# A change to a kernel

A Trainium2 kernel in raw Bass. Each change is traced through the code before it is run; then its result is given, and at the end why.

## The inputs

From the reference program:

~~~python
D_MODEL = 1024
BATCH = 1
SEQ = 256
DEPTH = 2
DEC_BATCH = 8
DEC_SEQ = 1
PAST_LEN = 1024
PAGE_SIZE = 128
BRANCH_W = D_MODEL // 2
HEAD_DIM = 64
ROPE_THETA = 500000.0
EPS = 1e-6
NEG = -1e30
FORCE = 1e9
Q_BLOCK = 128
HG_HEADS = 4
HG_K = BRANCH_W // HG_HEADS
HG_V = BRANCH_W // HG_HEADS
HG_CHUNK = 64
DSA_HEADS = BRANCH_W // HEAD_DIM
DSA_KV_HEADS = 2
IDX_HEADS = 8
IDX_DIM = 64
DSA_TOPK = 256
NSA_HEADS = BRANCH_W // HEAD_DIM
NSA_KV_HEADS = 2
CMP_BLOCK = 32
CMP_STRIDE = 16
CMP_HIDDEN = HEAD_DIM
SEL_BLOCK = 64
SEL_TOPN = 16
WINDOW = 512
DSA_KV_W = DSA_KV_HEADS * HEAD_DIM
NSA_KV_W = NSA_KV_HEADS * HEAD_DIM
IN_SPLITS = (
    HG_HEADS * HG_K, HG_HEADS * HG_K, HG_HEADS * HG_V, BRANCH_W,
    DSA_HEADS * HEAD_DIM, DSA_KV_W, DSA_KV_W, IDX_HEADS * IDX_DIM, IDX_DIM, IDX_HEADS, BRANCH_W,
    NSA_HEADS * HEAD_DIM, NSA_KV_W, NSA_KV_W, NSA_KV_W, NSA_KV_W, NSA_KV_W, NSA_KV_W, NSA_HEADS * 3, BRANCH_W,
    D_MODEL, D_MODEL, D_MODEL,
)
def setup_inputs(seed: int = 0) -> dict:
    key = jax.random.key(seed)
    ks = jax.random.split(key, 20)
    nrm = lambda k, shape, scale: scale * jax.random.normal(k, shape, jnp.float32)
    n_pages = PAST_LEN // PAGE_SIZE
    n_used = DEC_BATCH * n_pages
    n_phys = n_used + (n_used + 3) // 4
    page_table = jax.random.permutation(ks[2], n_phys)[:n_used].reshape(DEC_BATCH, n_pages).astype(jnp.int32)
    wc = min(WINDOW, PAST_LEN)
    return {
        'x_prompt': nrm(ks[0], (BATCH, SEQ, D_MODEL), 1.0),
        'x_sample': nrm(ks[1], (DEC_BATCH, DEC_SEQ, D_MODEL), 1.0),
        'cache_kv': nrm(ks[3], (DEPTH, n_phys, PAGE_SIZE, CACHE_W), 1.0),
        'page_table': page_table,
        'state_win': nrm(ks[4], (DEPTH, DEC_BATCH, wc, WIN_W), 1.0),
        'state_hgrn': nrm(ks[5], (DEPTH, DEC_BATCH, HG_HEADS, HG_K, HG_V), 0.3),
        'norm_g': 1.0 + nrm(ks[6], (DEPTH, D_MODEL), 0.02),
        'w_in': nrm(ks[7], (DEPTH, D_MODEL, IN_COLS), D_MODEL ** -0.5),
        'hgrn_lb_logits': nrm(ks[8], (DEPTH, HG_HEADS * HG_K), 0.5),
        'hgrn_onorm_g': 1.0 + nrm(ks[9], (DEPTH, HG_HEADS * HG_V), 0.02),
        'dsa_qk_norm_g': 1.0 + nrm(ks[10], (DEPTH, 2, HEAD_DIM), 0.02),
        'dsa_idx_k_norm_g': 1.0 + nrm(ks[11], (DEPTH, IDX_DIM), 0.02),
        'nsa_qk_norm_g': 1.0 + nrm(ks[12], (DEPTH, 4, HEAD_DIM), 0.02),
        'nsa_cmp_pe': nrm(ks[13], (DEPTH, 2, CMP_BLOCK, HEAD_DIM), 0.1),
        'nsa_cmp_w1': nrm(ks[14], (DEPTH, 2, CMP_BLOCK * HEAD_DIM, CMP_HIDDEN), (CMP_BLOCK * HEAD_DIM) ** -0.5),
        'nsa_cmp_b1': nrm(ks[15], (DEPTH, 2, CMP_HIDDEN), 0.01),
        'nsa_cmp_w2': nrm(ks[16], (DEPTH, 2, CMP_HIDDEN, HEAD_DIM), CMP_HIDDEN ** -0.5),
        'w_branch': nrm(ks[17], (DEPTH, 3, BRANCH_W, D_MODEL), BRANCH_W ** -0.5),
        'w_out': nrm(ks[18], (DEPTH, D_MODEL, D_MODEL), D_MODEL ** -0.5),
    }
def setup_inputs(seed=0):
    import zlib
    import numpy as np
    out = dict(_drawn_inputs(seed))
    spreads = {}
    factors = {'hgrn_onorm_g': 5.776,
     'dsa_qk_norm_g': 7.088,
     'dsa_idx_k_norm_g': 6.094,
     'nsa_qk_norm_g': 4.405,
     'nsa_cmp_pe': 5.228,
     'nsa_cmp_b1': 43.758}
    for name, (base, spread) in spreads.items():
        noise = np.random.default_rng([zlib.crc32(name.encode()), seed]).standard_normal(out[name].shape)
        drawn = base * np.exp(spread * noise) if base else spread * noise
        out[name] = jnp.asarray(drawn.astype(out[name].dtype))
    for name, factor in factors.items():
        out[name] = (out[name] * factor).astype(out[name].dtype)
    return out
~~~

## The kernel

This version passes the check below. Parts that the changes do not touch are left out, as marked.

~~~python
import numpy as np
import concourse.bass as bass
from concourse import mybir
from contextlib import ExitStack
F32 = mybir.dt.float32
I32 = mybir.dt.int32
ALU = mybir.AluOpType
ACT = mybir.ActivationFunctionType
AXX = mybir.AxisListType.X
D = 1024
LP = 256
NS = 8
LT = LP + NS
DEPTH = 2
PAST = 1024
# ... lines 16 to 18 left out
HD = 64
NH = 8
KD = D // 128
TOPK_P, TOPK_S = 64, 256
CB, CS = 32, 16
NCP = (LP - CB) // CS + 1
NCS = (PAST - CB) // CS + 1
SB = 64
NSEL = PAST // SB + 1
# ... lines 28 to 32 left out
ROWS = NS * NH
NU = NS * 4
ST = CS // 2
# ... lines 36 to 38 left out
NPAIR = NS // 2
# ... lines 40 to 76 left out
SQUARES = {GROUPS[n][0] + i: (b, i, n) for n, b in (("k", 0), ("dq", 1), ("nq", 0)) for i in range(GROUPS[n][1])}
# ... lines 78 to 98 left out
JOB_AT, LAST_JOB, NJOB = {}, {}, 0
# ... lines 100 to 219 left out
K_CMP, K_DSA, K_SEL, NKEY = 0, 2 * ST * 2 * NPB8, 2 * ST * 2 * NPB8 + PAGE, 2 * ST * 2 * NPB8 + 2 * PAGE
PAGE_PARTS = {"keys": (0, 128, NKEY), "vals": (128 * NKEY, 128, 256), "index": (128 * (NKEY + 256), HD, PAGE)}
NPAGE = 128 * (NKEY + 256) + HD * PAGE
def page_blocks(cache_kv):
    n = cache_kv.shape[1]
    cmp = cache_kv[..., 320:576].reshape(DEPTH, n, NPB8, ST, 2, 2, 2, HD)
    cmp = cmp.transpose(0, 1, 4, 7, 5, 3, 2, 6).reshape(DEPTH, n, 128, K_DSA)
# ... lines 227 to 239 left out
def hybrid_step(nc, x_cols, pages_kv, page_table, state_win, win_k, win_v, state_hgrn, weights, small_w, cmp_w1,
                const, gate_rows, y_cols, z_keys, z_vals, p_hgrn, s_win, s_hgrn):
    ctx = ExitStack()
    with ctx:
# ... lines 244 to 295 left out
        HVs, HK, od, dqk, FQ = at(11680, 128), at(11808, 128), at(11936, 128), at(12064, NS), at(12192, 4, ROWS)
# ... lines 297 to 313 left out
        S = at(14112, NS, 4, 128)
# ... lines 315 to 322 left out
        PT = (at(21280, 2, 512), at(16128, 2, 1024))
# ... lines 324 to 342 left out
        CV = at(25836, NS, 128)
        so = at(23312, 2, 512)
        o3 = at(26860, 4, 4, NS)
        PTc = at(26988, ROWS)
        sc4 = at(27052, 64)
        dr = at(27116, 64)
# ... lines 349 to 371 left out
        def K(name, rows=128):
            o, w = CONST[name]
            return cst[0:rows, o:o + w]
        ident, head_ones, ones = K("ident"), K("head_ones"), K("ones")
        lvl = K("levels").rearrange("p (l t) -> p l t", l=8).bitcast(I32)
        causal = K("causal")
        ps = ctx.enter_context(nc.psum_tensor("ps", [128, 8, 512], F32))
# ... lines 379 to 389 left out
            def mark(self, step):
                assert self.steps[self.done % len(self.steps)] == step, (step, self.steps, self.done)
                self.done += 1
                return 1
# ... lines 394 to 409 left out
        proj_ready, proj_free = sem("proj_ready"), sem("proj_free")
# ... lines 411 to 430 left out
        LV = list(range(9))
        hg_a = Steps("hg_a", ["gates", "ln"] + [f"e {i}" for i in LV] + ["far", "o", "kfT", "kd", "sfin", "od", "odT", "sq", "ln ss", "rs"])
        hg_v = Steps("hg_v", ["f", "d 0"] + sum([[f"d {i + 1}"] * (i < 8) + [f"m {i}"]
                     + ([f"a {i - 1}"] if i else ["a diag"]) * (i <= 7) for i in LV], []) + ["fq", "vd", "dqk", "sn 0", "sn 1"])
        hg_p = Steps("hg_p", ["a diag"] + [f"a {i}" for i in range(8)] + ["o", "kfT", "kd", "sfin", "qk", "od", "kv 0", "odT", "kv 1", "ss"])
# ... lines 436 to 451 left out
        dc_p = Steps("dc_p", ["w 0", "w 1", "w 2", "w 3", "new", "s cmp", "t cmp", "imp", "group imp", "PT", "oT"])
        dc_v = Steps("dc_v", [f"sum {p}" for p in range(NPAIR)] + ["s cmp", "n cmp", "imp", "drop", "masked", "new p", "scaled", "ev"])
        dc_a = Steps("dc_a", ["hb 0"] + sum([[f"hid {p}", f"c {p}", f"hb {p + 1}"] for p in range(NPAIR - 2)], [])
# ... lines 455 to 462 left out
        halves = (slice(0, HD), slice(HD, 128))
        HEADS = (0, 4, 1, 5, 2, 6, 3, 7)
        eight = [slice(32 * h, 32 * h + NS) for h in range(4)]
        all4 = slice(0, 96 + NS)
# ... lines 467 to 497 left out
        def page_numbers(engine, odd, seqs=range(NS)):
# ... lines 499 to 509 left out
        def load_keys(engine, l, u, odd, pages, sequences=(0, 1)):
# ... lines 511 to 529 left out
        def _(sp):
# ... lines 531 to 533 left out
            for l in range(DEPTH):
                l1 = bass.ds(l, 1)
                def send(name):
# ... lines 537 to 540 left out
                    if at_ >= NSLOT:
# ... lines 542 to 544 left out
                        elif old in SLAB_OF:
                            sp.wait_ge(proj_ready, l * NJOB + LAST_JOB[old])
# ... lines 547 to 629 left out
                sp.wait_ge(dc_p.sem, dc_p(l, "group imp"))
# ... lines 631 to 640 left out
        def _(pool):
# ... lines 642 to 646 left out
            for l in range(DEPTH):
# ... lines 648 to 660 left out
                pool.wait_ge(hg_a.sem, hg_a(l, "sfin"))
# ... lines 662 to 665 left out
                for u, h2 in enumerate(halves):
                    for kv, z in enumerate((Z_NCK, Z_NCV)):
                        for g, h in enumerate(halves):
# ... lines 669 to 711 left out
        def _(pe):
            mm = nc.tensor.matmul
            def keep_busy(bank, n):
                for _ in range(n):
                    mm(ps[:, bank, 0:LT], idle[:, 0:128], idle, start=True, stop=True)
# ... lines 717 to 723 left out
            for l in range(DEPTH):
                def project(name, only=None):
# ... lines 726 to 730 left out
                    for j, job in enumerate(jobs):
# ... lines 732 to 747 left out
                        pe.wait_ge(proj_free, l * NJOB + (n + 1))
# ... lines 749 to 754 left out
                        elif job[0] == "S":
                            heads = [slab_view(f"hi{i // 2}")[:, :, 128 * (i % 2):128 * (i % 2) + 128] for i in range(4)]
                            for k in range(KD):
                                for i in range(4):
                                    last = mm(ps[eight[i], n % 2, 0:128], hT[:, k, seq_cols], heads[i][:, k, :], start=(k == 0), stop=(k == KD - 1))
# ... lines 760 to 771 left out
                def seven(i):
# ... lines 773 to 780 left out
                    elif i == 1:
                        pe.wait_ge(proj_free, l * NJOB + JOB_AT["dkv", 1] + 1 + 2)
# ... lines 783 to 799 left out
                    elif i == 6:
                        pe.wait_ge(proj_free, l * NJOB + JOB_AT["nq1", 1] + 1 + 2)
# ... lines 802 to 813 left out
                def group(step):
# ... lines 815 to 826 left out
                for name in FRONT[1:]:
# ... lines 828 to 836 left out
                    else:
                        group(name)
                seven(6)
                group("ss nq")
# ... lines 841 to 845 left out
                for t in range(3):
                    n = 128 if t < 2 else NS
                    cols = slice(t * 128, t * 128 + n)
                    for i, z in enumerate((Z_DV, Z_NSV, Z_NWV)):
                        last = nc.tensor.transpose(ps[0:n, 2 + t, 128 * i:128 * i + 128], Z[:, z, cols], ident)
# ... lines 851 to 853 left out
                for t in range(2):
                    last = nc.tensor.transpose(ps[:, 2, t * NH:t * NH + NH], Z[0:NH, Z_IW, t * 128:t * 128 + 128], ident[0:NH, 0:NH])
                last.then_inc(pidx_p.sem, pidx_p.mark("iw"))
                def dots(n):
# ... lines 858 to 860 left out
                    r, j, bank = halves[h // 4], h % 4, 4 + n % 2
                    mm(ps[:, bank, 0:128], Z[r, Z_IQ + j, 0:128], Z[r, Z_IK, 0:128], start=True, stop=True)
                    mm(ps[:, bank, 128:384], Z[r, Z_IQ + j, 128:256], Z[r, Z_IK, 0:256], start=True, stop=True)\
                        .then_inc(pidx_p.sem, pidx_p.mark(f"dot {n}"))
                def key_scores(pair):
                    for i in range(2):
                        pe.wait_ge(ik_in[pair][i], (l + 1) * NPG * 16)
                    for i, h2 in enumerate(halves):
# ... lines 869 to 877 left out
                for h2 in halves:
# ... lines 879 to 898 left out
                last.then_inc(hg_p.sem, hg_p.mark("a diag"))
                project("hi1", 0)
                key_scores(3)
                def level_blocks(i):
                    if i < 5:
                        return [(h, h) for h in halves]
                    if i == 5:
                        return [(slice(r, r + 32), slice(r + 32, r + 64)) for r in (0, 64)]
                    return [(halves[0], halves[1])]
                def level(i):
# ... lines 909 to 915 left out
                            for h in range(4):
                                for s, q in level_blocks(i):
                                    x = m[:, h, t * 128 + s.start:t * 128 + s.stop]
                                    y = m[:, h, t * 128 + q.start:t * 128 + q.stop]
                                    last = mm(ps[s, b + t, h * 128 + q.start:h * 128 + q.stop], x, y, start=True, stop=True)
                    else:
                        for h in range(4):
                            last = mm(ps[:, 6, h * 128:h * 128 + 128], m[:, h, 0:128], m[:, h, 128:256], start=True, stop=True)
                    last.then_inc(hg_p.sem, hg_p.mark(f"a {i}"))
                level(0)
                project("hi1", 1)
                gates = iter(GATE_JOBS)
                mixes = iter(range(NMIX))
                def arrived(name):
# ... lines 930 to 942 stand in the diff
                    pe.wait_ge(mx_a.sem, mx_a(l, f"m {n}"))
                pe.wait_ge(sidx_a.sem, sidx_a(l, "relu"))
                for q in range(4):
                    h2 = halves[q // 2]
                    last = mm(ps[eight[q], 7, 0:NQ], iwS[h2], RI[h2, (q % 2) * NQ:(q % 2) * NQ + NQ], start=True, stop=True)
                last.then_inc(sidx_p.sem, sidx_p.mark("flat"))
                for i in range(1, 8):
                    level(i)
                    project(*next(gates))
                project(*next(gates))
                pe.wait_ge(hg_v.sem, hg_v(l, "a 6"))
                pe.wait_ge(sidx_v.sem, sidx_v(l, "flat"))
                pe.wait_ge(hg_a.sem, hg_a(l, "far"))
                pe.wait_ge(proj_free, l * NJOB + JOB_AT["hi1", 0] + 4)
# ... lines 957 to 961 left out
                last.then_inc(hg_p.sem, hg_p.mark("o"))
# ... lines 963 to 965 left out
                for t in range(2):
                    for h in range(4):
                        last = nc.tensor.transpose(ps[:, 2 + t, h * 128:h * 128 + 128], kf[:, h, t * 128:t * 128 + 128], ident)
                last.then_inc(hg_p.sem, hg_p.mark("kfT"))
                for h in range(4):
                    last = mm(ps[eight[h], 5, 0:128], kT[:, h, seq_cols], ident, start=True, stop=True)
                last.then_inc(hg_p.sem, hg_p.mark("kd"))
                project(*next(gates))
                pe.wait_ge(hg_a.sem, hg_a(l, "kfT"))
# ... lines 975 to 979 left out
                last.then_inc(hg_p.sem, hg_p.mark("sfin"))
                for h in range(4):
                    last = mm(ps[eight[h], 2, 0:NS], Zq[:, h, seq_cols], kT[:, h, seq_cols], start=True, stop=True)
                last.then_inc(hg_p.sem, hg_p.mark("qk"))
                project(*next(gates))
                pe.wait_ge(S_in, l * 16 + 16)
                pe.wait_ge(hg_v.sem, hg_v(l, "dqk"))
                pe.wait_ge(hg_a.sem, hg_a(l, "kd"))
                for s in range(NS):
                    for h in range(4):
                        mm(ps[eight[h], 5, 128:256], FQ[:, h, s * NS:(s + 1) * NS], S[:, s, h, :], start=(s == 0), stop=False)
                for h in range(4):
                    last = mm(ps[eight[h], 5, 128:256], dqk[eight[h], :], HVs[eight[h], :], start=False, stop=True)
                last.then_inc(hg_p.sem, hg_p.mark("od"))
                def outer(i):
                    for h in range(4):
                        last = mm(ps[:, (2, 3, 6, 7)[h], :], HK[eight[h], :], VD[eight[h], 4 * i:4 * i + 4, :], start=True, stop=True)
# ... lines 997 to 1005 stand in the diff
                for i in range(3):
                    last = mm(ps[:, (4, 5, 0)[i], 0:352], ones, HSQ[:, i * 352:(i + 1) * 352], start=True, stop=True)
                last.then_inc(hg_p.sem, hg_p.mark("ss"))
                def scores(a, t):
                    _, zq, zk = attn[a]
                    for j in range(4):
                        for g, r in enumerate(halves):
                            q = Z[r, zq + j, t * 128:t * 128 + 128]
                            if t == 0:
                                last = mm(ps[:, g, j * 128:j * 128 + 128], q, Z[r, zk, 0:128], start=True, stop=True)
                            else:
                                last = mm(ps[:, 2 + 2 * g + j // 2, (j % 2) * 256:(j % 2) * 256 + 256], q, Z[r, zk, 0:256], start=True, stop=True)
                    last.then_inc(at_p.sem, at_p.mark(f"s {a}{t}"))
                mixed(0)
                project(*next(gates))
                pe.wait_ge(hg_a.sem, hg_a(l, "ln ss"))
                pe.wait_ge(proj_free, l * NJOB + NJOB + 2)
# ... lines 1023 to 1025 left out
                mix(6)
                mix(7)
                mix(6, after=1)
                for a in range(3):
                    for t in range(2):
                        for g in range(2):
                            pe.wait_ge(at_v.sem, at_v(l, f"n {a}{t}{g}"))
                            if a and t == 0:
                                mixed(2 + 2 * a)
                            x = SX[t][:, g, :].rearrange("p (j s) -> p j s", j=4)
                            for kb in range(t + 1):
                                for j in range(4):
                                    last = nc.tensor.transpose(ps[:, (g, 2 + 2 * g + kb)[t], j * 128:j * 128 + 128], x[:, j, kb * 128:kb * 128 + 128], ident)
                            last.then_inc(at_p.sem, at_p.mark(f"t {a}{t}{g}"))
                    for t in range(2):
# ... lines 1041 to 1045 left out
                        mixed(3 + 2 * a)
                        for kb in range(t + 1):
                            for g, r in enumerate(halves):
                                last = mm(ps[r, 6 + t, :], values(a, kb)[:, r], PT[t][:, g, kb * 512:kb * 512 + 512], start=(kb == 0), stop=(kb == t))
                        last.then_inc(at_p.sem, at_p.mark(f"o {a}{t}"))
                    if a < 2:
                        pe.wait_ge(at_v.sem, at_v(l, f"s {a + 1}01"))
                        mix(0)
                        pe.wait_ge(at_v.sem, at_v(l, f"ev {a}0"))
                        mix(6)
# ... lines 1056 to 1066 left out
                mix(3)
# ... lines 1068 to 1071 left out
                mix(2, after=8)
                pe.wait_ge(cp_a.sem, cp_a(l, "out"))
                for t in range(2):
                    for h in (0, 4, 1, 5, 2, 6, 3, 7):
                        r, j = halves[h // 4], h % 4
                        last = mm(ps[:, 4 + 2 * (h // 4) + t, j * NCP:j * NCP + NCP], Z[r, Z_NQ + j, t * 128:t * 128 + 128], ckP[r, 0:NCP], start=True, stop=True)
                last.then_inc(cp_p.sem, cp_p.mark("s"))
                mix(3, after=9)
                pe.wait_ge(cp_v.sem, cp_v(l, "s"))
                mix(4)
                mixed(11)
                pe.wait_ge(cp_v.sem, cp_v(l, "n"))
                for t in range(2):
                    for h in range(NH):
                        last = nc.tensor.transpose(ps[0:NCP, h // 2, (h % 2) * 256 + t * 128:(h % 2) * 256 + t * 128 + 128], SC[:, t, h, :], ident)
                last.then_inc(cp_p.sem, cp_p.mark("t"))
                mix(7)
                pe.wait_ge(cp_a.sem, cp_a(l, "t"))
                for t in range(2):
                    for g, r in enumerate(halves):
                        if g == t:
                            mixed(12 + t)
# ... lines 1094 to 1097 left out
                for c in range(3):
# ... lines 1099 to 1104 left out
                    if c == 0:
                        pe.wait_ge(cp_a.sem, cp_a(l, "ev 7"))
                        mix(7)
                    elif c == 1:
                        pe.wait_ge(cp_v.sem, cp_v(l, "ev"))
                        mix(6)
                    else:
                        mix(7, after=14)
# ... lines 1113 to 1124 left out
                def compress(u):
                    p, hf = u // 2, u % 2
                    if hf == 0 and p >= 2:
                        pe.wait_ge(dc_a.sem, dc_a(l, f"c {p - 2}"))
# ... lines 1129 to 1136 left out
                def compressed(p):
                    pe.wait_ge(dc_a.sem, dc_a(l, f"hid {p}"))
                    b = 6 + p % 2
                    mm(ps[:, b, 0:2 * NCS], w2[:, 0, :], hid[:, 0, :, :], start=True, stop=True)
                    for e in range(2):
                        last = mm(ps[0:NCS, b, 128 + 128 * e:256 + 128 * e], hid[:, 1, e, :], w2[:, 1, :], start=True, stop=True)
                    last.then_inc(dc_p.sem, dc_p.mark(f"w {p}"))
                for u in range(NUNIT):
                    for i in range(2):
                        pe.wait_ge(page_in[u % 4][i], (l * 2 + u // 4 + 1) * 64)
                    if u == 0:
                        pe.wait_ge(cp_v.sem, cp_v(l, "gb 2"))
                        mixed(15)
                    if u == 2:
                        mixed(16)
# ... lines 1152 to 1157 left out
                for a, (h, c) in enumerate(((halves[0], 0), (halves[1], 0), (halves[0], NS))):
                    mm(ps[h, 5, c:c + NS], QF[:, 1 + min(a, 1), :], kn[:, a, :], start=True, stop=True)
                pe.wait_ge(dc_a.sem, dc_a(l, "c 2"))
                mix(6)
                compressed(NPAIR - 1)
                pe.wait_ge(sidx_v.sem, sidx_v(l, "left out"))
                mm(ps[0:ROWS, 5, 32:33], K("seq_rows")[eight[3]], dropped[eight[3], NQ:NQ + 1], start=True, stop=True)
                pe.wait_ge(dc_a.sem, dc_a(l, "scores"))
                for q in range(4):
                    last = mm(ps[0:ROWS, (0, 1, 2, 4)[q], 0:NQ], K("seq_rows")[eight[q]], dropped[eight[q], 0:NQ], start=True, stop=True)
                last.then_inc(dc_p.sem, dc_p.mark("new"))
                pe.wait_ge(dc_a.sem, dc_a(l, f"c {NPAIR - 1}"))
                for p in range(NPAIR):
                    for e in range(2):
                        last = mm(ps[quarter[e], 3, 0:NCS], queries_of(1, p + NPAIR * e), ckd[:, p + NPAIR * e, :], start=(p == 0), stop=(p == NPAIR - 1))
                last.then_inc(dc_p.sem, dc_p.mark("s cmp"))
# ... lines 1174 to 1189 stand in the diff
                for i in range(4):
                    nc.tensor.transpose(ps[:, 4, i * ROWS:(i + 1) * ROWS], SW[0:ROWS, i * 128:i * 128 + 128], ident[0:ROWS, 0:ROWS])
                nc.tensor.transpose(ps[0:NS, 4, 256:384], dr[:, 24:24 + NS], ident)
                nc.tensor.transpose(ps[0:NS, 4, 384:448], dr[0:ROWS, 32:32 + NS], ident[0:ROWS, 0:ROWS]).then_inc(dc_p.sem, dc_p.mark("PT"))
                mix(3)
                pe.wait_ge(dc_a.sem, dc_a(l, "PT"))
                for a in range(3):
                    for b in range(NS):
                        mm(ps[eight[b % 4], 4 * (b // 4) + a, 0:128], pn8[:, a * ROWS + b * NH:a * ROWS + (b + 1) * NH], vn[:, a, :],
                           start=True, stop=False)
                pe.wait_ge(v_in[0], (l + 1) * NS * 4 * 16)
                pe.wait_ge(v_in[1], (l + 1) * NS * 5 * 16)
                for k in (1, 0):
                    for i in range(NPG):
                        for a in range(2):
                            for q in range(4):
                                b = 4 * k + q
                                mm(ps[eight[q], 4 * k + a, 0:128], PTd[:, 2 * i + a, b * NH:(b + 1) * NH], V[:, b, i, a, :],
                                   start=False, stop=i == NPG - 1)
                    for i in range(4):
                        for q in range(4):
                            b = 4 * k + q
                            last = mm(ps[eight[q], 4 * k + 2, 0:128], PTd[:, 2 * NPG + i, b * NH:(b + 1) * NH], Vw[:, b, i, :], start=False, stop=i == 3)
                    last.then_inc(dx_p.sem, dx_p.mark(f"x {k}"))
                    mix(3, after=22 - k)
                pe.wait_ge(dc_v.sem, dc_v(l, "scaled"))
                for k in range(2):
                    for a in range(4):
                        last = nc.tensor.transpose(ps[:, 6 + k, a * 128:a * 128 + 96 + NH], so[all4, k, a * 128:a * 128 + 128], ident[all4, all4])
                last.then_inc(dc_p.sem, dc_p.mark("oT"))
                for a in range(3):
                    if a == 1:
                        pe.wait_ge(dc_v.sem, dc_v(l, "ev"))
                    for i in range(2):
                        v = arrived(f"b{a}{i}")
                        for dd in range(4):
                            d = 4 * i + dd
                            if a == 0 and d == 3:
                                mixed(23)
# ... lines 1229 to 1246 left out
        IW_SCALE = NH ** -0.5 * HD ** -0.5
        taken = float(np.float32(TAKEN))
        @block.scalar
        def _(act):
# ... lines 1251 to 1256 left out
            act.sem_inc(proj_free, 2)
            small_loads(nc.scalar, 0)
            act.wait_ge(init_done, 2)
            for l in range(DEPTH):
# ... lines 1261 to 1271 left out
                act.sem_inc(proj_free, 4)
# ... lines 1273 to 1275 left out
                def evacuate(name, only=None):
                    for j, job in enumerate(SLAB_OF[name][2]):
# ... lines 1278 to 1280 left out
                        act.wait_ge(proj_ready, l * NJOB + (n + 1))
                        src = ps[0:min(job[3], 128), n % 2, 0:LT]
                        if job[0] == "F":
                            copy(fT[:, job[1], :], src).then_inc(proj_free, 1)
                            continue
                        if job[0] == "S":
                            for i in range(4):
                                last = copy(HVs[eight[i], :], ps[eight[i], n % 2, 0:128])
                            last.then_inc(proj_free, 1)
                            continue
                        if name == "ikw":
                            b, i, _ = SQUARES[Z_IK]
                            for h in halves:
                                copy(Z[h, Z_IK, :], ps[0:HD, n % 2, 0:LT])
                                A(SQ[b][h, i, :], ps[0:HD, n % 2, 0:LT], ACT.Square)
                            copy(Z[0:56, Z_IW, :], ps[HD:120, n % 2, 0:LT]).then_inc(proj_free, 1)
                            continue
                        if job[0] == "Y":
                            copy(Y[:, job[1] // 4, job[1] % 4, :], src).then_inc(proj_free, 1)
                            continue
                        if job[1] in SQUARES and job[0] == "T":
                            b, i, group = SQUARES[job[1]]
                            copy(Z[:, job[1], :], src)
                            A(SQ[b][:, i, :], src, ACT.Square).then_inc(proj_free, 1)
                            if job[1] == (Z_NWK if group == "k" else GROUPS[group][0] + 3):
                                act.drain().then_inc(grp_a.sem, grp_a.mark(f"sq {group}"))
                            continue
                        if job[0] == "T":
                            A(Z[0:job[3], job[1], :], src, ACT.Silu if name[:2] == "hq" else ACT.Copy).then_inc(proj_free, 1)
                            continue
                        w, o = job[3], job[4]
                        copy(HV[:, :, o:o + w], ps[:, n % 2, :].rearrange("p (t c) -> p t c", t=2)[:, :, 0:w]).then_inc(proj_free, 1)
                def squares(i):
                    act.wait_ge(sv_v.sem, sv_v(l, f"c {i}"))
                    for job in SLAB_OF[SEVEN[i]][2]:
                        if job[1] in SQUARES:
                            b, c, group = SQUARES[job[1]]
                            A(SQ[b][:, c, :], Z[:, job[1], :], ACT.Square)
                            if job[1] == (Z_NWK if group == "k" else GROUPS[group][0] + 3):
                                act.drain().then_inc(grp_a.sem, grp_a.mark(f"sq {group}"))
# ... lines 1321 to 1350 left out
                copy(iwP, ps[:, 2, 0:2 * NH].rearrange("p (t h) -> p t h", t=2), IW_SCALE).then_inc(pidx_a.sem, pidx_a.mark("iw"))
# ... lines 1352 to 1368 left out
                act.drain().then_inc(hg_a.sem, hg_a.mark("gates"))
                act.wait_ge(hg_v.sem, hg_v(l, "f"))
                A(D_, fT[:, :, 0:LP], ACT.Ln).then_inc(hg_a.sem, hg_a.mark("ln"))
                evacuate("hi0")
                DE = (E_, D_)
                for i in range(2):
                    act.wait_ge(hg_v.sem, hg_v(l, f"d {i}"))
                    A(DE[i], DE[i], ACT.Exp).then_inc(hg_a.sem, hg_a.mark(f"e {i}"))
# ... lines 1377 to 1382 left out
                def take(bank, func=ACT.Copy):
                    n = next(mixes)
                    act.wait_ge(mx_p.sem, mx_p(l, f"m {n}"))
                    if n == 0:
                        act.wait_ge(rows_out, l * 32 + 32)
                    A(mix_at[n], ps[:, bank, 0:LT], func).then_inc(mx_a.sem, mx_a.mark(f"m {n}"))
                for i in range(2, 9):
                    act.wait_ge(hg_v.sem, hg_v(l, f"d {i}"))
                    A(DE[i % 2], DE[i % 2], ACT.Exp).then_inc(hg_a.sem, hg_a.mark(f"e {i}"))
                    evacuate(*next(gates))
                act.wait_ge(hg_p.sem, hg_p(l, "a 7"))
                copy(AT[:, 2, :, :], ps[:, 6, :].rearrange("p (h t) -> p h t", h=4)).then_inc(hg_a.sem, hg_a.mark("far"))
                evacuate(*next(gates))
                act.wait_ge(hg_p.sem, hg_p(l, "o"))
                for t in range(2):
                    last = copy(HO[:, :, t * 128:t * 128 + 128], ps[:, 6 + t, :].rearrange("p (h t) -> p h t", h=4))
                last.then_inc(hg_a.sem, hg_a.mark("o"))
                evacuate(*next(gates))
                act.wait_ge(hg_p.sem, hg_p(l, "kfT"))
                copy(M_[:, 1, :].rearrange("p (b c) -> p b c", b=2), ps[:, 2:4, :]).then_inc(hg_a.sem, hg_a.mark("kfT"))
                act.wait_ge(hg_p.sem, hg_p(l, "kd"))
                copy(HK[all4], ps[all4, 5, 0:128]).then_inc(hg_a.sem, hg_a.mark("kd"))
                evacuate(*next(gates))
                act.wait_ge(hg_p.sem, hg_p(l, "sfin"))
                copy(cb[:, :, 0:128], ps[:, 4, :].rearrange("p (h v) -> p h v", h=4)).then_inc(hg_a.sem, hg_a.mark("sfin"))
# ... lines 1408 to 1410 left out
                act.wait_ge(hg_p.sem, hg_p(l, "od"))
                copy(od[all4], ps[all4, 5, 128:256]).then_inc(hg_a.sem, hg_a.mark("od"))
                act.wait_ge(hg_p.sem, hg_p(l, "odT"))
                copy(HO[:, :, seq_cols], ps[:, 4, 0:128].rearrange("p (h s) -> p h s", h=4)[:, :, 0:NS]).then_inc(hg_a.sem, hg_a.mark("odT"))
                act.drain()
                A(HSQ, HO.rearrange("p h t -> p (h t)"), ACT.Square).then_inc(hg_a.sem, hg_a.mark("sq"))
                A(spare[:, :], epsb[:, :], ACT.Ln)
                take(1)
                act.wait_ge(hg_p.sem, hg_p(l, "ss"))
                hsq = HSQ.rearrange("p (i c) -> p i c", i=3)
                A(hsq[:, 0:2, :], ps[:, 4:6, 0:352], ACT.Ln, scale=1.0 / 128, bias=epsb[:, :])
                A(hsq[:, 2, :], ps[:, 0, 0:352], ACT.Ln, scale=1.0 / 128, bias=epsb[:, :]).then_inc(hg_a.sem, hg_a.mark("ln ss"))
                act.drain()
                A(HSQ, HSQ, ACT.Exp, scale=-0.5).then_inc(hg_a.sem, hg_a.mark("rs"))
                evacuate(*next(gates))
                def exps(a):
                    for t, g in GH:
# ... lines 1428 to 1433 left out
                        if a == 0 and (t, g) != (0, 0):
                            take((6, 7, 6)[2 * t + g - 1])
                        if a and t:
                            take((0, 6)[g])
# ... lines 1438 to 1459 left out
                take(2)
# ... lines 1461 to 1463 left out
                take(3)
                take(2)
# ... lines 1466 to 1470 left out
                take(3)
                take(4)
                act.wait_ge(cp_p.sem, cp_p(l, "t"))
                copy(PTC[0:NCP].rearrange("p h t -> p (h t)").rearrange("p (b c) -> p b c", b=4), ps[0:NCP, 0:4, :]).then_inc(cp_a.sem, cp_a.mark("t"))
                take(7)
                act.wait_ge(cp_p.sem, cp_p(l, "o"))
                for g in (1, 0):
                    r, b = halves[g], 5 + 2 * g
                    copy(OC[r, 0, :, 128:256], ps[r, b, :].rearrange("p (j t) -> p j t", j=4)).then_inc(cp_a.sem, cp_a.mark(f"ev {b}"))
                for c in range(3):
                    take((7, 6, 7)[c])
                def pair_blocks(p, rows):
                    return ps[rows, 6 + p % 2, :].rearrange("p (x n g) -> p x n g", x=4, g=2)
                def shift(p):
                    act.wait_ge(pg_p.sem, pg_p(l, f"u {2 * p + 1}"))
                    lo, hi = halves
                    copy(hb[lo], pair_blocks(p, hi)[:, :, 1:, 0])
                    copy(hb[hi], pair_blocks(p, lo)[:, :, 0:NCS, 1]).then_inc(dc_a.sem, dc_a.mark(f"hb {p}"))
                def hidden(p):
                    act.wait_ge(dc_v.sem, dc_v(l, f"sum {p}"))
# ... lines 1491 to 1493 left out
                    last.then_inc(dc_a.sem, dc_a.mark(f"hid {p}"))
                def take_compressed(p):
                    act.wait_ge(dc_p.sem, dc_p(l, f"w {p}"))
                    copy(ckd.rearrange("p (e q) n -> p q e n", e=2)[:, p], ps[:, 6 + p % 2, 0:2 * NCS].rearrange("p (e n) -> p e n", e=2))
                    copy(CV[0:NCS].rearrange("p (e q) n -> p q e n", e=2)[:, p], ps[0:NCS, 6 + p % 2, 128:384].rearrange("p (e n) -> p e n", e=2))\
                        .then_inc(dc_a.sem, dc_a.mark(f"c {p}"))
# ... lines 1500 to 1503 left out
                    take_compressed(p)
                shift(NPAIR - 1)
                copy(SS[:, 0:PAST].rearrange("p (b c) -> p b c", b=2), ps[:, 0:2, :], SCALE)
                for th in range(2):
                    copy(SW[0:ROWS, 256 * th:256 * th + 256], ps[halves[th], 2, 0:256], SCALE)
                act.drain().then_inc(dc_a.sem, dc_a.mark("scores"))
                hidden(NPAIR - 1)
                take(6)
                take_compressed(NPAIR - 1)
                act.wait_ge(dc_v.sem, dc_v(l, "s cmp"))
                A(sc4[0:ROWS, 0:NCS], sc4[0:ROWS, 0:NCS], ACT.Exp, bias=st[0:ROWS, 40:41], accum_out=sa[0:ROWS, 40:41])
                act.drain().then_inc(dc_a.sem, dc_a.mark("e cmp"))
                A(SW[0:ROWS, 0:WIN + 1], SW[0:ROWS, 0:WIN + 1], ACT.Exp, bias=st[0:ROWS, 44:45], accum_out=sa[0:ROWS, 44:45])
                act.drain().then_inc(dc_a.sem, dc_a.mark("e w"))
# ... lines 1518 to 1524 stand in the diff
                take(5)
                act.wait_ge(dc_p.sem, dc_p(l, "PT"))
                for i in range(2):
                    copy(PTd[:, 8 * i:8 * i + 8, :].rearrange("p i r -> p (i r)"), ps[:, 2 + 4 * i, :])
                copy(PTd[:, 16:20, :].rearrange("p i r -> p (i r)"), ps[:, 4, 0:256])
                copy(pn8, ps[0:NS, 4, 256:448])
                act.drain().then_inc(dc_a.sem, dc_a.mark("PT"))
                take(3)
                take(3, ACT.Sigmoid)
                act.drain()
                for a in range(3):
                    if a == 0:
                        act.wait_ge(back_in, l * 16 + 16)
# ... lines 1538 to 1540 left out
                take(3, ACT.Sigmoid)
        @block.vector
        def _(ve):
# ... lines 1544 to 1587 left out
            for l in range(DEPTH):
                def scaled(n):
                    name, j = ("iq0", "iq1")[n // 2], n % 2
                    ve.wait_ge(proj_ready, l * NJOB + (n + 1))
# ... lines 1592 to 1706 left out
                for g, h in enumerate(halves):
# ... lines 1708 to 1713 left out
                i8 = ident[0:NS, 0:NH]
                TT(iwD, Z[0:NH, Z_IW, seq_cols].unsqueeze(2).to_broadcast([NH, NS, NH]), i8.unsqueeze(1).to_broadcast([NH, NS, NH]), ALU.mult)\
# ... lines 1716 to 1719 left out
                for u, h2 in enumerate(halves):
                    for g, h in enumerate(halves):
                        TC(qi[h2, :, u * NH + 4 * g:u * NH + 4 * g + 4], Z[h, Z_IQ:Z_IQ + 4, LP + u:LT:2].rearrange("p j a -> p a j"))
                ve.wait_ge(sidx_p.sem, sidx_p(l, "iwb"))
                STT(iwS, ps[:, 6, 0:NS], IW_SCALE, K("own_s"), ALU.mult, ALU.mult)
                ve.drain().then_inc(sidx_v.sem, sidx_v.mark("iws"))
                for n, h in enumerate(HEADS):
# ... lines 1727 to 1733 left out
                    if n == 5:
                        rotation("nq", 4)
                        ve.drain()
                        for g, h2 in enumerate(halves):
# ... lines 1738 to 1741 left out
                        for a in range(2):
                            TC(QC[:, a, :].rearrange("p (b x) -> p b x", b=NS)[:, :, 0:NH], qf[:, 1 + a, :, :])
# ... lines 1744 to 1752 left out
                TT(i2, i2, K("seq_rows", NS), ALU.mult)
                ve.drain()
                ve.memset(scores_in[0:96, NQ:NQ + 1], taken)
                RED(scores_in[eight[3], NQ:NQ + 1], i2, AXX, ALU.add)
                ve.drain().then_inc(sidx_v.sem, sidx_v.mark("new"))
                ve.wait_ge(hg_a.sem, hg_a(l, "gates"))
# ... lines 1759 to 1763 left out
                ve.wait_ge(hg_a.sem, hg_a(l, "ln"))
                for h in range(4):
                    nc.vector.tensor_tensor_scan(cb[:, h, :], K("chunk_reset"), D_[:, h, :], 0.0, ALU.mult, ALU.add)
# ... lines 1767 to 1802 left out
                def merge(i, banks, level):
                    ve.wait_ge(hg_p.sem, hg_p(l, "a diag" if i < 0 else f"a {i}"))
# ... lines 1805 to 1807 left out
                    elif i < 6:
                        areas = [(h, h) for h in halves]
                    else:
                        areas = [halves]
# ... lines 1812 to 1817 left out
                def left_out(rounds):
                    for n in rounds:
                        x = unsorted if n else scores_in
                        nc.vector.max(sorted_[all4, 8 * n:8 * n + 8], x[all4])
                        ve.drain()
                        if n < TOPK_S // 8 - 1:
                            nc.vector.match_replace(unsorted[all4], sorted_[all4, 8 * n:8 * n + 8], x[all4], taken)
                            ve.drain()
                def best_of_pairs():
                    for a in (0, 2):
                        TC(pairs_[eight[a]], sorted_[eight[a + 1]])
                    ve.drain()
                    for a, best in ((0, ALU.max), (2, ALU.min)):
                        STT(sorted_[eight[a]], pairs_[eight[a]], -1.0, sorted_[eight[a]], ALU.mult, best)
# ... lines 1832 to 1891 left out
                for i in range(9):
                    if i < 8:
                        decays(i + 1)
                    ve.wait_ge(hg_a.sem, hg_a(l, f"e {i}"))
# ... lines 1896 to 1916 left out
                TT(VD[all4], HVs[all4].unsqueeze(1).to_broadcast([96 + NS, NS, 128]),
                   K("own_32")[all4].unsqueeze(2).to_broadcast([96 + NS, NS, 128]), ALU.mult).then_inc(hg_v.sem, hg_v.mark("vd"))
# ... lines 1919 to 1926 left out
                ve.wait_ge(hg_p.sem, hg_p(l, "qk"))
                TT(dqk[all4], ps[all4, 2, 0:NS], K("own_32")[all4], ALU.mult).then_inc(hg_v.sem, hg_v.mark("dqk"))
                left_out(range(0, 4))
                ve.wait_ge(S_in, l * 16 + 16)
                for i in range(2):
                    ve.wait_ge(hg_p.sem, hg_p(l, f"kv {i}"))
# ... lines 1933 to 1964 left out
                ve.wait_ge(hg_a.sem, hg_a(l, "rs"))
# ... lines 1966 to 2027 left out
                def join(p):
                    ve.wait_ge(dc_a.sem, dc_a(l, f"hb {p}"))
# ... lines 2030 to 2032 left out
                    TT(hs[hi], x[hi][:, :, 1:, 1], hb[hi], ALU.add).then_inc(dc_v.sem, dc_v.mark(f"sum {p}"))
# ... lines 2034 to 2049 left out
                ve.wait_ge(dc_a.sem, dc_a(l, "scores"))
                ve.wait_ge(dc_p.sem, dc_p(l, "new"))
# ... lines 2052 to 2069 left out
                ve.wait_ge(dc_p.sem, dc_p(l, "s cmp"))
# ... lines 2071 to 2073 left out
                RED(c40, c4, AXX, ALU.max, negate=True).then_inc(dc_v.sem, dc_v.mark("s cmp"))
                ve.wait_ge(dc_a.sem, dc_a(l, "e cmp"))
                nc.vector.reciprocal(c40, sa[0:ROWS, 40:41])
                ve.drain()
                TS(c4, c4, c40, None, ALU.mult).then_inc(dc_v.sem, dc_v.mark("n cmp"))
                ve.wait_ge(dc_a.sem, dc_a(l, "e w"))
# ... lines 2080 to 2085 left out
                ve.wait_ge(dc_p.sem, dc_p(l, "imp"))
                d17 = dr[lo, 0:NSEL]
                TC(d17, ps[lo, 3, 0:NSEL]).then_inc(dc_v.sem, dc_v.mark("imp"))
                ve.wait_ge(dc_p.sem, dc_p(l, "group imp"))
# ... lines 2090 to 2100 left out
                ve.drain().then_inc(dc_v.sem, dc_v.mark("drop"))
# ... lines 2102 to 2105 left out
                ve.drain().then_inc(dc_v.sem, dc_v.mark("masked"))
                ve.wait_ge(dc_a.sem, dc_a(l, "e"))
# ... lines 2108 to 2112 left out
                ve.drain().then_inc(dc_v.sem, dc_v.mark("new p"))
# ... lines 2114 to 2118 left out
                ve.drain().then_inc(dc_v.sem, dc_v.mark("scaled"))
                ve.wait_ge(dc_p.sem, dc_p(l, "oT"))
# ... lines 2121 to 2132 left out
                ve.drain().then_inc(dc_v.sem, dc_v.mark("ev"))
# ... lines 2134 to 2203 left out
~~~

## The check

Each version is built for the chip and then run in the instruction-level simulator with its race detector on. The run must end, and the outputs must be finite and agree with the reference within bounds. A version can fail by a data race, a semaphore race, a deadlock, NaN or inf, wrong values, a read of memory that it has not written, or a refusal by the build. The simulator fills memory that was never written with NaN and refuses most reads of bytes that still belong to an earlier tile. The race detector takes semaphore waits and drains, with what follows from them, as order. Queue order serves between TensorE's matmuls and transposes, except in the row-tile case below; on another engine it does not order a compute instruction's write after an earlier compute instruction's read, whatever the distance. It also counts as data races, when nothing orders them, two engines on one PSUM bank and 32-partition quadrant, reads included; two matmuls from different row tiles of one tiling mode into one bank and quadrant; and two Pool instructions in which different Q7 cores both read or both write the same 16 partitions, the cores being counted from each operand's start partition. A wait on an engine's compute instruction covers its earlier compute instructions. Most reads of SBUF or PSUM bytes last written under another tensor's name are refused, padding included.

## Change 1, to the kernel above

~~~diff
--- before.py
+++ after.py
@@ -930,13 +930,15 @@
                     slot, use, dmas = SLOT_AT[name]
                     pe.wait_ge(slab_in[slot], (l * SLOT_DMAS[slot] + dmas) * 16)
                     return slab_view(name)
-                def mix(bank, after=None):
+                def mix(bank, after=None, between=None):
                     n = next(mixes)
                     if after is not None:
                         pe.wait_ge(mx_a.sem, mx_a(l, f"m {after}"))
                     a, d = n // KD, n % KD
                     v = arrived(f"m{a}{d // 2}")
                     for k in range(KD):
+                        if between and k == 2:
+                            between()
                         last = mm(ps[:, bank, 0:LT], v[:, k, (d % 2) * 128:(d % 2) * 128 + 128], hT[:, k, :], start=(k == 0), stop=(k == KD - 1))
                     last.then_inc(mx_p.sem, mx_p.mark(f"m {n}"))
                 def mixed(n):
@@ -997,9 +999,11 @@
                     last.then_inc(hg_p.sem, hg_p.mark(f"kv {i}"))
                 pe.wait_ge(hg_v.sem, hg_v(l, "vd"))
                 outer(0)
-                pe.wait_ge(hg_a.sem, hg_a(l, "od"))
-                nc.tensor.transpose(ps[:, 4, all4], od[all4], ident[all4, all4]).then_inc(hg_p.sem, hg_p.mark("odT"))
-                mix(1)
+                def seq_outputs():
+                    pe.wait_ge(hg_a.sem, hg_a(l, "od"))
+                    nc.tensor.transpose(ps[:, 4, all4], od[all4], ident[all4, all4]).then_inc(hg_p.sem, hg_p.mark("odT"))
+                pe.wait_ge(proj_free, l * NJOB + NJOB + 1)
+                mix(1, between=seq_outputs)
                 pe.wait_ge(hg_v.sem, hg_v(l, "sn 0"))
                 outer(1)
                 pe.wait_ge(hg_a.sem, hg_a(l, "sq"))
@@ -1174,16 +1178,17 @@
                 mix(6, after=17)
                 pe.wait_ge(dc_v.sem, dc_v(l, "n cmp"))
                 nc.tensor.transpose(ps[0:NCS, 4, 0:ROWS], sc4[0:ROWS, 0:NCS], ident[0:ROWS, 0:ROWS]).then_inc(dc_p.sem, dc_p.mark("t cmp"))
-                pe.wait_ge(dc_a.sem, dc_a(l, "t cmp"))
-                mm(ps[halves[1], 3, 0:NSEL], PTc[0:NCS, :], K("cover", NCS), start=True, stop=True).then_inc(dc_p.sem, dc_p.mark("imp"))
-                for b in range(NS):
-                    mm(ps[eight[b % 4], 7, b // 4 * 128:b // 4 * 128 + 128], PTc[0:NCS, b * NH:(b + 1) * NH], CV[0:NCS, b, :], start=True, stop=True)
-                pe.wait_ge(dc_v.sem, dc_v(l, "imp"))
-                mm(ps[halves[1], 3, 0:NSEL], K("group_sum")[halves[1], :], dr[halves[1], 0:NSEL], start=True, stop=True)\
-                    .then_inc(dc_p.sem, dc_p.mark("group imp"))
-                mix(6, after=18)
+                def block_scores():
+                    pe.wait_ge(dc_a.sem, dc_a(l, "t cmp"))
+                    mm(ps[halves[1], 3, 0:NSEL], PTc[0:NCS, :], K("cover", NCS), start=True, stop=True).then_inc(dc_p.sem, dc_p.mark("imp"))
+                    for b in range(NS):
+                        mm(ps[eight[b % 4], 7, b // 4 * 128:b // 4 * 128 + 128], PTc[0:NCS, b * NH:(b + 1) * NH], CV[0:NCS, b, :], start=True, stop=True)
+                    pe.wait_ge(dc_v.sem, dc_v(l, "imp"))
+                    mm(ps[halves[1], 3, 0:NSEL], K("group_sum")[halves[1], :], dr[halves[1], 0:NSEL], start=True, stop=True)\
+                        .then_inc(dc_p.sem, dc_p.mark("group imp"))
+                mix(0, between=block_scores)
                 mix(5)
-                mixed(19)
+                mixed(18)
                 pe.wait_ge(dc_v.sem, dc_v(l, "new p"))
                 for i in range(8):
                     nc.tensor.transpose(ps[:, 2 + 4 * (i // 4), (i % 4) * 128:(i % 4) * 128 + 128], SS[:, i * 128:i * 128 + 128], ident)
@@ -1518,7 +1523,7 @@
                 take(6)
                 act.wait_ge(dc_p.sem, dc_p(l, "t cmp"))
                 copy(PTc[0:NCS, :], ps[0:NCS, 4, 0:ROWS]).then_inc(dc_a.sem, dc_a.mark("t cmp"))
-                take(6)
+                take(0)
                 act.wait_ge(dc_v.sem, dc_v(l, "masked"))
                 A(SS[:, 0:PAST + 1], SS[:, 0:PAST + 1], ACT.Exp, bias=st[:, 43:44], accum_out=sa[:, 43:44])
                 act.drain().then_inc(dc_a.sem, dc_a.mark("e"))
~~~

### Trace

1. Hunks in order.
 - `mix` gains `between`, called before the matmul of k = 2.
 - The wait on `hg_a` "od" and the transpose into bank 4 move into `seq_outputs`, run inside mix 0 (bank 1). A wait on `proj_free` for `l * NJOB + NJOB + 1` is put in front.
 - The waits on "t cmp" and "imp", with the matmuls into banks 3 and 7, move into `block_scores`, run inside `mix(0, between=...)`. This replaces `mix(6, after=18)`, and `mixed(19)` becomes `mixed(18)`.
 - ScalarE's matching `take(6)` becomes `take(0)`.

2. Numbering of mixes, PE against ScalarE. n = 0 is bank 1; 1 to 3 are banks 6, 7, 6; 4 to 7 are 0, 6, 0, 6. From `take(2)`, `take(3)`, `take(2)`, `take(3)`, `take(4)`, `take(7)`, n = 8 to 13 are 2, 3, 2, 3, 4, 7. The c loop gives 14, 15, 16 on 7, 6, 7. `mix(6)` before `compressed(NPAIR - 1)` is 17, and `mix(6, after=17)` is 18. The changed one is 19 on bank 0, `mix(5)` is 20, and the three `mix(3)` are 21, 22, 23. That agrees with `after=22 - k` and `mixed(23)`. The ScalarE takes are 17: 6, 18: 6, 19: 0, 20: 5, so banks match on both sides.

3. Does mix 0 overwrite bank 1 while a projection is being evacuated? The start credit is 2, and `project` waits for `l * NJOB + (n + 1)`. Job n evacuated therefore means a count of `l * NJOB + n + 3`. The wait for `l * NJOB + NJOB + 1` means job NJOB-2 is evacuated. Only job NJOB-1 remains, and its `project` is issued after `mixed(0)`. Both projection banks are thus free of earlier jobs, whichever parity NJOB has. The old "od" wait gave the same cover; the new one replaces it.

4. Can that wait be met at all? ScalarE prints 7 gate evacuations in the loop, one after "far", one after "o", one after "kd" and one after "rs": 11. PE prints 7, one more, one after "kd", one after "qk" and the last: 11. `BRANCH_W` gates of three branches make 12 blocks of 128, so each side has one in left-out lines. On ScalarE that fits the lines between "sfin" and the "od" wait, and on PE those between "o" and "kfT". The evacuation of job NJOB-2 then needs only `proj_ready`, not "odT", so no cycle forms.

5. Can another increment meet the wait too early? The printed increments of `proj_free` are ScalarE's, in program order, and the next layer's `sem_inc` comes after this layer's whole stream. VectorE's `scaled` body is partly left out, but the iq jobs are long past here, since later jobs' waits already need them. The threshold keeps the form of the existing `NJOB + 2`.

6. Trip through mix 0: `arrived("m00")`, k = 0 with `start=True`, k = 1, then the "od" wait and the transpose to bank 4, then k = 2 to 7, stop at 7. Does the transpose disturb the open group? By the Trainium skill's page on PSUM, `first_mm` clears bits in the output's own 2 KiB bank only. Bank 4 is not bank 1, so the partial sum of bank 1 stands. Bank 4 earlier held "sfin", which ScalarE copies before marking "od", and the wait on "od" still precedes the transpose.

7. Step names: `hg_p` wants "od", "kv 0", "odT", "kv 1". The call order is `outer(0)` with kv 0, then odT inside the mix, then `outer(1)`. The assertion holds. ScalarE waits for "odT", squares, then does `take(1)`; mix 0 completes without needing the squares. No mutual wait arises.

8. Now odT waits for slab m00. Could the sender of m00 wait on odT? The printed slot rule waits on `proj_ready` of the old slab's last job, and the twelfth gate job is issued only after mix 0 in the old order too. Other SP lines are left out. The printed ones show no dependence on odT.

9. Slab for mix 19: a = 2, d = 3, name m21. Mix 18 has d = 2, name m21 also. SP's `wait_ge(dc_p.sem, dc_p(l, "group imp"))` could have made a cycle if m21 were sent after it, because the group-imp matmul now sits behind `arrived`. Mix 18 already needed that same slab before "t cmp", so the wait has been satisfied.

10. Is bank 0 free when mix 19 starts? Its last writes are the "new" matmuls, `ps[0:ROWS, (0, 1, 2, 4)[q], 0:NQ]`. ScalarE's copy of scores from banks 0 and 1 precedes dc_a "scores", which PE awaited. VectorE waits for "scores" and "new", then has left-out lines, then waits for "s cmp". PE waits for dc_v "n cmp" before mix 19, which covers every VectorE instruction up to that mark. Bank 4, which carries another quarter of "new", is overwritten by the "t cmp" transpose after this same wait. That fits all four quarters being read by then. A later VectorE read of bank 0 would have to be in unseen lines, and none is printed.

11. Inside mix 19: k = 0, 1 on bank 0; wait for dc_a "t cmp"; imp to bank 3, eight products to bank 7; wait for dc_v "imp"; group imp to bank 3; then k = 2 to 7. Does anything touch bank 0 meanwhile? Banks 3 and 7 only, so accumulation bits and row-tile rules are unaffected. ScalarE copies "t cmp" before `take(0)`, so the awaited mark does not need mix 19. VectorE's imp needs "e w", marked before `take(6)` of mix 18. No cycle. `dc_p` order stays "t cmp", "imp", "group imp", "PT".

12. Is the dropped `after=18` harmful? It protected bank 6, which mix 19 no longer uses. The transposes `2 + 4 * (i // 4)` write banks 2 and 6 after `mixed(18)`, which is bank 6's last reader. Bank 0's next writer is the `pn8` matmul with `start=True`, after dc_a "PT". ScalarE marks "PT" after `take(0)` and `take(5)`, so the read of mix 19 is covered even without `mixed(19)`.

13. `mix(5)` still follows the wait on dc_v "imp", now inside `block_scores`, so bank 5's column 32 keeps its ordering. Closures `seq_outputs` and `block_scores` use names of the current layer and run at once. Operands and shapes are unchanged, and no SBUF is added.

14. Weighing: no certain fault appears. The riskiest new access is mix 19's write to bank 0 against VectorE's reads of "new", closed by the dc_v "n cmp" wait; next is bank 1, closed by the `NJOB + 1` wait. The residual doubt lies in left-out VectorE and SP lines. The forecast is a pass.

Verdict before the run: it passes the check (chance of passing: 88 in 100).

### Result

The version passed the check. It also gave the right result on a Trainium2 chip.

## Why change 1 passed

A near version failed with a data race:

~~~text
PsumBankConflict: PSUM bank conflict (core 0): PE WRITE(ps) and the earlier Activation READ(ps) both use PSUM bank 1, partitions 0-31, and nothing orders them: the earlier instruction is Activation instruction #95 and engine PE is only synchronized with Activation instructions through #94.
Prior Instruction I-7226 : ACT Activation wait:S[proj_ready]>=28 out=[dt.float32@Y_set+2376:[[3168, 128], [1, 264]]] in=[dt.float32@ps_set+512:[[4096, 128], [1, 264]], 0, 1, 0] func=ActivationFunctionType.Copy  update:S[proj_free]++1
[cut]
~~~

From that version to this one:

~~~diff
--- before.py
+++ after.py
@@ -1003,4 +1003,5 @@
                     pe.wait_ge(hg_a.sem, hg_a(l, "od"))
                     nc.tensor.transpose(ps[:, 4, all4], od[all4], ident[all4, all4]).then_inc(hg_p.sem, hg_p.mark("odT"))
+                pe.wait_ge(proj_free, l * NJOB + NJOB + 1)
                 mix(1, between=seq_outputs)
                 pe.wait_ge(hg_v.sem, hg_v(l, "sn 0"))
~~~

The weak place is the first mix. Its first two matmuls write `ps[:, bank, 0:LT]` in bank 1 before `seq_outputs` reaches its wait on `hg_a` "od". Projection jobs alternate over banks 0 and 1 through `n % 2`, and ScalarE may still be copying one of them.

`pe.wait_ge(proj_free, l * NJOB + NJOB + 1)` closes this. `proj_free` starts at 2 and rises by one per job that ScalarE evacuates. A printed `act.sem_inc(proj_free, 4)` in each layer fits the four iq jobs that VectorE takes in `scaled`. So within a layer NJOB + 1 means NJOB - 1 jobs are out, job NJOB-2 among them. The last job is projected only after `mixed(0)`.

The near version lacks only that line. Its message names a PE write to bank 1 against Activation instruction #95, with PE synchronized only through #94. The prior instruction waits for `proj_ready` at 28, so it is layer 0's job 27, an odd number and so in bank 1. It ends in `S[proj_free]++1`, the semaphore of the added wait. Job 27 is job NJOB-3, which is out by then too; NJOB's value is not printed.

The rule comes from the message and the check: two engines on one PSUM bank and quadrant need an order. The PSUM page gives the chip's side, a collision error with wrong data. The transpose inside the open group is harmless, since `first_mm` clears bits only in its own bank, and it writes bank 4.

The trace in hindsight. The forecast was right. Steps 3 and 4 decided it: the first counts what `proj_free` at NJOB + 1 guarantees, the second that it can be reached without "odT". The near run confirms bank 1 as a real risk, though step 14 ranked it behind bank 0. 

Among the places that rested on left-out lines are step 3's claim that the old "od" wait "gave the same cover", step 4's placing of the twelfth gate job, step 8's look at the sender of m00, and step 10's assumption that VectorE's reads of "new" precede "n cmp". The pass settles for the simulator that the added wait is met and that bank 0 is ordered for mix 19. It does not show the left-out lines themselves.

To carry over. When a wait is moved inside a matmul group, check what the matmuls now issued ahead of it lose, above all whether another engine's read of their PSUM bank was ordered only through that wait, and count the replacement wait from the semaphore's starting credit.
